# A change to a kernel

A Trainium2 kernel in raw Bass. Each change is traced through the code before it is run; then its result is given, and at the end why.

## The inputs

From the reference program:

~~~python
D_MODEL = 2048
BATCH = 1
SEQ = 128
DEPTH = 2
DEC_BATCH = 1
DEC_SEQ = 256
PAST_LEN = 128
GRID_W = 64
HEAD_DIM = 64
ATTN_W = D_MODEL // 2
N_HEADS = ATTN_W // HEAD_DIM
N_KV_HEADS = 4
GQA_GROUP = N_HEADS // N_KV_HEADS
KV_W = N_KV_HEADS * HEAD_DIM
POOL_W = D_MODEL // 4
POOL_WINDOWS = (2, 4, 8, 16)
POOL_GROUPS = len(POOL_WINDOWS)
POOL_GW = POOL_W // POOL_GROUPS
CONV_W = D_MODEL // 4
CONV_K = 31
MIX_W = ATTN_W + POOL_W + CONV_W
IN_W = ATTN_W + 2 * KV_W + POOL_W + 2 * CONV_W
WINDOW = 128
BLOCK = 128
D_FF = 4 * D_MODEL
ROPE_BASE = 10000.0
EPS = 1e-6
NEG = -1e30
kernel_name = 'hybrid_pool_swa_conformer_flow_step'
_drawn_inputs = setup_inputs
def setup_inputs(seed: int = 0) -> dict:
    key = jax.random.key(seed)
    ks = jax.random.split(key, 24)
    def nrm(k, shape, scale):
        return jax.random.normal(k, shape, jnp.float32) * scale
    return {
        'x_prompt': nrm(ks[0], (BATCH, SEQ, D_MODEL), 1.0),
        'x_sample': nrm(ks[1], (DEC_BATCH, DEC_SEQ, D_MODEL), 1.0),
        'cache_k': nrm(ks[2], (DEC_BATCH, DEPTH, PAST_LEN, N_KV_HEADS, HEAD_DIM), 1.0),
        'cache_v': nrm(ks[3], (DEC_BATCH, DEPTH, PAST_LEN, N_KV_HEADS, HEAD_DIM), 1.0),
        'c': nrm(ks[4], (DEC_BATCH, D_MODEL), 1.0),
        'c_ctx': nrm(ks[5], (D_MODEL,), 1.0),
        'w_ada': nrm(ks[6], (DEPTH, D_MODEL, 6 * D_MODEL), D_MODEL ** -0.5),
        'b_ada': nrm(ks[7], (DEPTH, 6 * D_MODEL), 0.02),
        'g_pre1': 1.0 + nrm(ks[8], (DEPTH, D_MODEL), 0.02),
        'g_post1': 1.0 + nrm(ks[9], (DEPTH, D_MODEL), 0.02),
        'g_pre2': 1.0 + nrm(ks[10], (DEPTH, D_MODEL), 0.02),
        'g_post2': 1.0 + nrm(ks[11], (DEPTH, D_MODEL), 0.02),
        'w_in': nrm(ks[12], (DEPTH, D_MODEL, IN_W), D_MODEL ** -0.5),
        'sink': nrm(ks[13], (DEPTH, N_HEADS), 0.5),
        'w_pool': nrm(ks[14], (DEPTH, POOL_GROUPS, POOL_GW, POOL_GW), POOL_GW ** -0.5),
        'pool_scale': 1.0 + nrm(ks[15], (DEPTH, POOL_W), 0.1),
        'conv_dw': nrm(ks[16], (DEPTH, CONV_K, CONV_W), CONV_K ** -0.5),
        'conv_b': nrm(ks[17], (DEPTH, CONV_W), 0.02),
        'conv_ln_g': 1.0 + nrm(ks[18], (DEPTH, CONV_W), 0.02),
        'conv_ln_b': nrm(ks[19], (DEPTH, CONV_W), 0.02),
        'w_conv_pw': nrm(ks[20], (DEPTH, CONV_W, CONV_W), CONV_W ** -0.5),
        'w_out': nrm(ks[21], (DEPTH, MIX_W, D_MODEL), MIX_W ** -0.5),
        'w_mlp1': nrm(ks[22], (DEPTH, D_MODEL, D_FF), D_MODEL ** -0.5),
        'w_mlp2': nrm(ks[23], (DEPTH, D_FF, D_MODEL), D_FF ** -0.5),
    }
def setup_inputs(seed=0):
    import zlib
    import numpy as np
    out = dict(_drawn_inputs(seed))
    spreads = {}
    factors = {'g_pre1': 2.946,
     'g_post1': 4.326,
     'g_pre2': 4.622,
     'g_post2': 4.843,
     'sink': 64.0,
     'conv_b': 7.116,
     'conv_ln_g': 8.0,
     'conv_ln_b': 8.0,
     'cache_k': 8.0,
     'cache_v': 8.0}
    for name, (base, spread) in spreads.items():
        noise = np.random.default_rng([zlib.crc32(name.encode()), seed]).standard_normal(out[name].shape)
        drawn = base * np.exp(spread * noise) if base else spread * noise
        out[name] = __import__('jax').numpy.asarray(drawn.astype(out[name].dtype))
    for name, factor in factors.items():
        out[name] = (out[name] * factor).astype(out[name].dtype)
    return out
~~~

## The kernel

This version passes the check below. Parts that the changes do not touch are left out, as marked.

~~~python
from contextlib import ExitStack
import concourse.bass as bass
from concourse import mybir
F32 = mybir.dt.float32
F32R = mybir.dt.float32r
ALU = mybir.AluOpType
ACT = mybir.ActivationFunctionType
AX_X = mybir.AxisListType.X
P = 128
D = 2048
DEPTH = 2
CTX, LAT = 128, 256
TOK = CTX + LAT
GROUPS = ((0, 0, CTX), (1, CTX, TOK))
DT = D // P
# ... lines 16 to 18 left out
TAPS = 31
# ... lines 20 to 23 left out
Q0, K0, V0, PU0, CA0, CG0 = 0, 8, 10, 12, 16, 20
SLOTS = 4
UC = 256
CHUNK = 8
CHUNKS = D_FF // P // CHUNK
NC = 512
TT = TOK // P
# ... lines 31 to 35 left out
B_LAYER = B_MLP + CHUNKS * B_CHUNK
ADA_BLOCKS = 5 * D // UC
ADA_WIDE = 6 * D // NC
MODS_END = (ADA_BLOCKS, ADA_BLOCKS + ADA_WIDE)
# ... lines 40 to 46 stand in the diff
def half_of_quad(layer, lo):
    return {k: 2 * s + h for s in range(len(WIDE_BLOCKS[layer][lo])) for h, k in enumerate(WIDE_QUADS[s])}
def turn_of_quad(layer, lo):
    return {WIDE_TURNS[s]: s for s in range(len(WIDE_BLOCKS[layer][lo]))}
# ... lines 51 to 59 stand in the diff
BANK_SUM, BANK_VAR = 4, 5
BANK_ACC, BANK_ADA = 4, 7
MOD = 256
TURN_BANKS = (0, 1, 4, 5)
G_PRE1, G_POST1, G_PRE2, G_POST2 = 0, 16, 32, 48
POOL_S, CONV_B, LN_G, LN_B = 64, 68, 72, 76
# ... lines 66 to 71 stand in the diff
    return range(*done)
def place(n):
    return (n + 2) % 4
def group(t):
    return min(t, 1)
class Chain:
# ... lines 78 to 85 left out
    def link(self, instruction):
        self.wait(self.mark(instruction))
def backbone(nc, x_prompt, x_sample, cache_k, cache_v, c, c_ctx, w_ada, b_ada, g_pre1, g_post1, g_pre2,
# ... lines 89 to 91 left out
    with ctx:
# ... lines 93 to 98 left out
        def at(name, shape, dt, offset):
            return nc.alloc_sbuf_tensor_at(name, [P, *shape], dt, offset=base + offset)
# ... lines 101 to 114 left out
        full = new("full", [DT, TOK])
# ... lines 116 to 122 left out
        ones = new("ones", [P])
        fold = new("fold", [32])
        sel = fold[:, 0:2]
        cond = new("cond", [DT, 32])
        folded = cond[:, :, 2:4].rearrange("p n g -> p g n")
        mods = new("mods", [DEPTH, 6 * DT, 2])
        sums_at = top[0]
        ada_sums = new("ada_sums", [2, NC])
        rstd = at("rstd", [TOK], F32, sums_at)
# ... lines 132 to 135 left out
        pb = new("pb", [DEPTH, 6 * DT])
        pc = new("pc", [DEPTH, 4 * TAPS])
        coef = new("coef", [4, DT, 2])
        sinks = new("sinks", [DEPTH, HEADS])
        nsinks = new("nsinks", [DEPTH, HEADS])
        small = new("small", [6, 2, 2])
        row_max, nbias, sink_in, sink_e, row_sum, rden = (small[:, i, :, :] for i in range(6))
# ... lines 143 to 150 stand in the diff
        ck = at("ck", [256], F32, t_off(prob_n + 4 * LAT))
        k_out = at("k_out", [256], F32, t_off(prob_n + 4 * LAT + 256))
# ... lines 153 to 159 stand in the diff
        prob = at("prob", [2, 2, TOK], F32, t_off(0))
        prob_t = at("prob_t", [2, 3, 256], F32, t_off(prob_n))
        mix_t = at("mix_t", [2, TT, NC], F32, t_off(2 * prob_n))
        pool_a = at("pool_a", [4, POOL_PAD], F32, z_at + 4 * 16 * TOK)
        edge = at("edge", [4, 2, 2, P_HALF], F32, z_at + 4 * (16 * TOK + 4 * POOL_PAD))
        pool_b = at("pool_b", [TOK + 96], F32, z_at + 4 * 22 * TOK)
        assert 4 * POOL_PAD + 128 <= 6 * TOK and POOL_PAD <= TOK + 96
        kd = at("kd", [KV_HEADS, 512], F32, z_at + 4 * 16 * TOK)
        vt = at("vt", [4, 256], F32, z_at + 4 * (16 * TOK + 2048))
        facc = at("facc", [4, TT, NC], F32, z_at)
        gated = at("gated", [TT, NC], F32, z_at + 4 * 20 * TOK)
# ... lines 171 to 173 left out
        ss_f = at("ss_f", [TT, 4], F32, stats_at)
        ss_x = at("ss_x", [TT, 4], F32, stats_at + 64)
        sum_f = at("sum_f", [TT], F32, stats_at + 128)
        sum_x = at("sum_x", [TT], F32, stats_at + 160)
        std_f = at("std_f", [TT], F32, stats_at + 192)
        std_x = at("std_x", [TT], F32, stats_at + 224)
        inv_f = at("inv_f", [TT], F32, stats_at + 256)
        inv_x = at("inv_x", [TT], F32, stats_at + 288)
        rows = at("rows", [6, P], F32, z_at + 4 * 16 * TOK)
        cond_t = at("cond_t", [2, 2 * DT], F32, z_at + 4 * 18 * TOK)
        c_rows = at("c_rows", [P], F32, z_at + 4 * 19 * TOK)
        ps = ctx.enter_context(nc.psum_tensor("ps", [P, 8, 512], F32))
        def sems(names):
            return [sem(n) for n in names.split()]
        raw_landed = [sem(f"raw_landed{s}") for s in range(SLOTS)]
        ada_landed = [sem(f"ada_landed{s}") for s in range(SLOTS)]
        hi_ready, lo_ready, unit_used, acc_free = sems("hi_ready lo_ready unit_used acc_free")
        acc_done, acc_added, side_done, side_free = sems("acc_done acc_added side_done side_free")
        f_done, f_added, f_squared, gate_ready, gate_done, coefs_ready = sems(
            "f_done f_added f_squared gate_ready gate_done coefs_ready")
        sum_f_ready, std_f_ready, x_squared, sum_x_ready, std_x_ready, xn_ready = sems(
            "sum_f_ready std_f_ready x_squared sum_x_ready std_x_ready xn_ready")
        xt_ready, full_act, full_dve, norm_hi, norm_lo = sems("xt_ready full_act full_dve norm_hi norm_lo")
        x0_squared, x0_var, x0_std, x0_ready = sems("x0_squared x0_var x0_std x0_ready")
        ada_used, ada_copied, ada_turned, mods_ready, sums_flipped, sums_folded = sems(
            "ada_used ada_copied ada_turned mods_ready sums_flipped sums_folded")
        rows_landed, sinks_landed, consts_ready = sems("rows_landed sinks_landed consts_ready")
        prompt_landed, sample_landed = sems("prompt_landed sample_landed")
        rows_turned, cond_raw, cond_sig, cond_ready, x_turned, x_copied = sems(
            "rows_turned cond_raw cond_sig cond_ready x_turned x_copied")
        x_updated, full_ready, h_hi_ready, h_ready = sems("x_updated full_ready h_hi_ready h_ready")
        conv_w_landed, pads_ready, sig_ready, conv_ready, ln_sum, cen_ready, csq_ready, csq_used = sems(
            "conv_w_landed pads_ready sig_ready conv_ready ln_sum cen_ready csq_ready csq_used")
        glu_ready, edge_landed = sems("glu_ready edge_landed")
        masks_ready = sem("masks_ready")
# ... lines 209 to 216 stand in the diff
        y_stored, c_landed, c_turned = sems("y_stored c_landed c_turned")
        dve_chain, pool_chain = sems("dve_chain pool_chain")
        def quad(layer, phase):
            return layer * Q_LAYER + phase
        def blk(layer, phase):
            return layer * B_LAYER + phase
        def per_token(t, n, lo=0, hi=TOK):
            return t[:, lo:hi].unsqueeze(1).to_broadcast([P, n, hi - lo])
        def wide(w, j):
            return w[:, j % 4, :, :].rearrange("p a b -> p (a b)").rearrange("p (k n) -> p k n", k=2)
        def tokens(t):
            return slice(P * t, P * t + P)
        block = ctx.enter_context(nc.Block())
        @block.sync
        def _(sp):
            def load_unit(j, q, src, wait=True):
                if wait:
                    sp.wait_ge(lo_ready, 4 * q + j - 3)
                sp.dma_start(raw[:, j % 4, :, :], src).then_inc(raw_landed[j % 4], 16)
            def load_wide(j, q, w, layer, row, col):
                sp.wait_ge(lo_ready, 4 * q + j - 3)
                src = w[layer, bass.ds(row, 2 * P), bass.ds(col, NC)].rearrange("(k p) n -> p k n", p=P)
                sp.dma_start(wide(raw, j), src).then_inc(raw_landed[j % 4], 16)
            def load_ada(layer, m, j, wait=True):
# ... lines 241 to 243 left out
                src = w_ada[layer, 512 * j:512 * j + 512, bass.ds(m * UC, UC)]
                sp.dma_start(ada_raw[:, j, :, :], src.rearrange("(k p) n -> p k n", p=P)).then_inc(ada_landed[j], 16)
            def load_ada_wide(layer, lo, i, b, j):
                sp.wait_ge(ada_used, wide_before(layer, lo, i, 0) * 8 + (4 * (ADA_BLOCKS + b) + j - 3))
                of, begin, step = WIDE_BLOCKS[layer][lo][b // 2]
                src = w_ada[of, 1024 * (b % 2) + 2 * P * j:1024 * (b % 2) + 2 * P * j + 2 * P, bass.ds(i * (step * NC) + begin * NC, NC)]
                sp.dma_start(wide(ada_raw, j), src.rearrange("(k p) n -> p k n", p=P)).then_inc(ada_landed[j], 16)
# ... lines 251 to 257 left out
            for g, w in enumerate((c_ctx, c[0])):
                sp.dma_start(c_rows[DT * g:DT * g + DT, :], w.rearrange("(t p) -> t p", p=P)).then_inc(c_landed, 16)
# ... lines 260 to 263 left out
            for j in range(4):
                load_unit(j, 0, part(w_in, 0, 512 * j, CA0 * P), wait=False)
# ... lines 266 to 323 left out
            for t in range(TT):
                for half in range(2):
                    sp.wait_ge(x_updated, 36 + 4 * t + 2 * half + 2)
                    cols = slice(D // 2 * half, D // 2 * half + D // 2)
                    sp.dma_start(outs[t][:, cols], x[:, t, cols]).then_inc(y_stored, 16)
            sp.wait_ge(y_stored, 16 * 2 * TT)
        @block.gpsimd
        def _(pool):
            chain = Chain(pool, pool_chain)
            nc.gpsimd.memset(ones[:, :], 1.0).then_inc(consts_ready, 1)
            nc.gpsimd.memset(cond[:, :, :], 0.0).then_inc(consts_ready, 1)
            chain.link(nc.gpsimd.memset(ident[:, :], 0.0))
            chain.link(nc.gpsimd.memset(fold[:, :], 0.0))
            for i in range(4):
                chain.link(nc.gpsimd.affine_select(out=fold[:, :], in_=fold[:, :], compare_op=ALU.not_equal, fill=1.0,
# ... lines 339 to 341 left out
            for layer in range(DEPTH):
                if layer == 0:
                    pool.wait_ge(h_ready, 8)
                else:
# ... lines 346 to 354 stand in the diff
                    nc.gpsimd.affine_select(out=masks[:, i, :], in_=masks[:, i, :], compare_op=ALU.is_ge,
                                            fill=-1e30 / SCALE, base=0, pattern=[[2 * i - 1, P]],
                                            channel_multiplier=1 - 2 * i).then_inc(masks_ready, 1)
# ... lines 358 to 360 left out
                nc.gpsimd.memset(pool_a[:, :, P_HALF + CTX:POOL_LAT], 0.0)
                nc.gpsimd.memset(pool_a[:, :, POOL_LAT + LAT:POOL_PAD], 0.0)
                pool.wait_ge(acc_free, blk(layer, 6))
                nc.gpsimd.tensor_copy(pool_a[:, :, P_HALF:P_HALF + CTX], z[:, PU0:PU0 + 4, 0:CTX])
                chain.link(nc.gpsimd.tensor_copy(pool_a[:, :, POOL_LAT:POOL_LAT + LAT], z[:, PU0:PU0 + 4, CTX:TOK]))
                pool.wait_ge(edge_landed, 16 * (layer + 1))
                for g, w in enumerate(POOL_WINDOWS):
                    here, there, span = pool_a[:, g, :], pool_b[:, 0:POOL_PAD], 1
                    while span < w:
                        n = POOL_PAD - 2 * span + 1
                        chain.link(nc.gpsimd.tensor_tensor(there[:, 0:n], here[:, 0:n], here[:, span:span + n], ALU.add))
                        here, there, span = there, here, 2 * span
                    if g % 2 == 0:
                        chain.link(nc.gpsimd.tensor_copy(pool_a[:, g, 0:n], pool_b[:, 0:n]))
                    for s, (start, length) in enumerate(((P_HALF, CTX), (POOL_LAT, LAT))):
                        for e, off in enumerate((0, length - P_HALF)):
                            a = start + off - w // 2
                            chain.link(nc.gpsimd.tensor_tensor(pool_a[:, g, a:a + P_HALF], pool_a[:, g, a:a + P_HALF],
                                                               edge[:, g, s, e, :], ALU.mult))
                nc.gpsimd.memset(pool_b[:, 0:1], 0.0).then_inc(pool_summed, 1)
                pool.wait_ge(csq_used, layer + 1)
                pool.dma_start(cos_t[:, :], rope_cos).then_inc(rope_landed, 16)
                pool.dma_start(sin_t[:, :], rope_sin).then_inc(rope_landed, 16)
                pool.dma_start(ck[:, :], cache_k[0, layer].rearrange("t h d -> t (h d)")).then_inc(rope_landed, 16)
                pool.wait_ge(conv_act, layer + 1)
                pool.dma_start(vt[:, 3, :], cache_v[0, layer].rearrange("t h d -> t (h d)")).then_inc(cachev_landed, 16)
                pool.wait_ge(v_ready, 2 * (layer + 1))
                pool.dma_start(new_k[0, layer].rearrange("t h d -> t (h d)"), k_out[:, :]).then_inc(kv_out, 16)
                pool.dma_start(new_v[0, layer].rearrange("t h d -> t (h d)"), vt[:, 0, :]).then_inc(kv_out, 16)
                done = layer * LAST
                def normalise(s):
                    n, k = (TOK if STEPS[s][1] else CTX), s % 2
                    pool.wait_ge(rden_ready, done + s + 1)
                    nc.gpsimd.tensor_tensor(prob[:, k, :, 0:n], prob[:, k, :, 0:n], rden[:, k, :].unsqueeze(2).to_broadcast([P, 2, n]),
                                            ALU.mult).then_inc(pn_ready, 1)
                def out_low(s):
                    pair, what = STEPS[s]
                    pool.wait_ge(o_hi, done + s + 1)
                    nc.gpsimd.tensor_tensor(h_lo[:, pair, tokens(what)], o_sb[:, s % 2, :], h_hi[:, pair, tokens(what)].bitcast(F32),
                                            ALU.subtract).then_inc(o_done, 1)
# ... lines 401 to 409 left out
        def _(act):
# ... lines 411 to 516 left out
            for layer in range(DEPTH):
# ... lines 518 to 520 left out
                nc.scalar.activation(z[:, CG0:CG0 + 4, :], z[:, CG0:CG0 + 4, :], ACT.Sigmoid).then_inc(sig_ready, 1)
                for k, tile in enumerate((PU0, K0, Q0)):
                    eight_units(quad(layer, Q_IN + 4) + k * 2, two_out(tile))
                def center_squares():
                    act.wait_ge(cen_ready, layer + 1)
                    nc.scalar.activation(centered_sq[:, :, :], act_in[:, :, :], ACT.Square).then_inc(csq_ready, 1)
                def ln_root():
                    act.wait_ge(lnv_ready, layer + 1)
                    nc.scalar.activation(rstd[:, :], rstd[:, :], ACT.Sqrt).then_inc(lnstd_ready, 1)
                def silu_gate():
                    act.wait_ge(ln_ready, layer + 1)
                    act.wait_ge(pooled, layer + 1)
                    nc.scalar.activation(z[:, CG0:CG0 + 4, :], act_in[:, :, :], ACT.Sigmoid).then_inc(silu_sig, 1)
# ... lines 534 to 538 left out
                act.wait_ge(kv_turned, layer + 1)
                act.wait_ge(conv_act, layer + 1)
                nc.scalar.activation(vt[:, 0:2, :], ps[:, 4, :].rearrange("p (b n) -> p b n", n=256), ACT.Copy)
                nc.scalar.activation(vt[:, 2, :], ps[:, 5, 0:256], ACT.Copy).then_inc(v_ready, 1)
                nc.scalar.activation(k_out[:, :], ps[:, 5, 256:512], ACT.Copy).then_inc(v_ready, 1)
# ... lines 544 to 547 left out
                def exps(s):
                    pair, what = STEPS[s]
                    n, k = (TOK if what else CTX), s % 2
# ... lines 551 to 562 left out
                def side_copy(n, t):
                    if t < 2:
                        act.wait_ge(side_done, 8 * layer + 2 * n + t + 1)
                    else:
                        act.wait_ge(unit_used, 4 * (quad(layer, Q_OUT) + n) + 4)
                    if n == 2 and t == 0:
                        act.wait_ge(kv_out, 32 * (layer + 1))
                    dst = facc[:, place(n), t, :] if n < 2 else mix_t[:, n - 2, t, :]
                    nc.scalar.activation(dst, ps[:, BANK_ACC + t, :], ACT.Copy).then_inc(side_free, 1)
                def side_high(u):
                    q, j = quad(layer, Q_OUT) + u // 4, u % 4
                    act.wait_ge(unit_used, 4 * q + j + 1)
                    w_high(j, q + 1)
                for i in range(LAST + 4):
                    if i >= 4:
# ... lines 578 to 593 stand in the diff
                        act.wait_ge(unit_used, 4 * q + j + 1)
                        w_high(j, q + 1)
                    for t in range(TT):
                        square_f(2 * layer, n, t)
# ... lines 598 to 631 left out
        def _(dve):
# ... lines 633 to 636 left out
            def w_low(j, q):
                dve.wait_ge(hi_ready, 4 * q + (j + 1))
                nc.vector.tensor_tensor(w_lo[:, j % 4, :, :], raw[:, j % 4, :, :], w_hi[:, j % 4, :, :].bitcast(F32),
                                        ALU.subtract).then_inc(lo_ready, 1)
# ... lines 641 to 671 left out
            def gate_f(r, n, t):
# ... lines 673 to 677 left out
                src = facc[:, place(n), t, :]
                nc.vector.tensor_tensor(src if n < 3 else gated[:, t, :], src, ps[:, 2 * (n % 2) + group(t), :],
                                        ALU.mult).then_inc(gate_done, 1)
            def sum_squares_f(r, t):
                dve.wait_ge(f_squared, 12 * r + 9 + t + 1)
                chain.link(nc.vector.reduce_sum(inv_f[:, t:t + 1], ss_f[:, t, :], AX_X))
                nc.vector.tensor_scalar(sum_f[:, t:t + 1], inv_f[:, t:t + 1], 1.0 / D, EPS, ALU.mult, ALU.add).then_inc(sum_f_ready, 1)
            def update_x(r, t):
# ... lines 686 to 688 left out
                for n in range(4):
                    cols = slice(NC * n, NC * n + NC)
                    src = facc[:, place(n), t, :] if n < 3 else gated[:, t, :]
                    nc.vector.scalar_tensor_tensor(out=x[:, t, cols], in0=src, scalar=inv_f[:, t:t + 1], in1=x[:, t, cols],
                                                   op0=ALU.mult, op1=ALU.add).then_inc(x_updated, 1)
            def sum_squares_x(r, t):
                dve.wait_ge(x_squared, 12 * r + 4 * t + 4)
                chain.link(nc.vector.reduce_sum(inv_x[:, t:t + 1], ss_x[:, t, :], AX_X))
                nc.vector.tensor_scalar(sum_x[:, t:t + 1], inv_x[:, t:t + 1], 1.0 / D, EPS, ALU.mult, ALU.add).then_inc(sum_x_ready, 1)
            def scale_x(p, t, signal):
                for half in range(2):
                    a = place(2 * half)
                    src = x[:, t, D // 2 * half:D // 2 * half + D // 2].rearrange("p (a b) -> p a b", b=NC)
                    nc.vector.tensor_scalar(facc[:, a:a + 2, t, :], src, inv_x[:, t:t + 1], None, ALU.mult).then_inc(signal, 1)
# ... lines 703 to 714 left out
            def norm_low(p, t, g):
                dve.wait_ge(norm_hi, 12 * (p - 1) + 4 * t + g + 1)
                kts = slice(4 * g, 4 * g + 4)
                nc.vector.tensor_tensor(h_lo[:, kts, tokens(t)], full[:, kts, tokens(t)], h_hi[:, kts, tokens(t)].bitcast(F32),
                                        ALU.subtract).then_inc(norm_lo, 1)
# ... lines 720 to 757 left out
            def scale_coef(k, layer, sc, g0):
                nc.vector.scalar_tensor_tensor(out=coef[:, k, :, :], in0=mods[:, layer, sc:sc + DT, :], scalar=1.0,
                                               in1=gain(k, layer, g0), op0=ALU.add, op1=ALU.mult).then_inc(coefs_ready, 1)
            def gate_coef(k, layer, g, g0):
                nc.vector.tensor_tensor(coef[:, k, :, :], mods[:, layer, g:g + DT, :], gain(k, layer, g0), ALU.mult).then_inc(coefs_ready, 1)
            dve.wait_ge(c_turned, 1)
            nc.vector.tensor_copy(cond_t[:, 0, :], ps[:, BANK_SUM, 0:2 * DT]).then_inc(cond_raw, 1)
# ... lines 765 to 769 left out
            dve.wait_ge(x0_squared, TT)
            nc.vector.tensor_scalar(sum_x[:, :], ss_x[:, :, 0], 1.0 / D, EPS, ALU.mult, ALU.add).then_inc(x0_var, 1)
# ... lines 772 to 781 left out
            chain.link(nc.vector.tensor_scalar(nsinks[:, :, :], sinks[:, :, :], -1.0, None, ALU.mult))
# ... lines 783 to 789 left out
            with dve.Fori(0, 8) as i:
# ... lines 791 to 794 left out
                chain.link(nc.vector.scalar_tensor_tensor(
                    out=coef[:, 0, bass.ds(i * 2, 2), :], in0=mods[:, 0, bass.ds(i * 2 + SC1, 2), :], scalar=1.0,
                    in1=pa[:, 0, bass.ds(i * 2 + G_PRE1, 2)].unsqueeze(2).to_broadcast([P, 2, 2]), op0=ALU.add, op1=ALU.mult))
                for t in range(2):
                    for g, a, b in GROUPS:
                        last = nc.vector.tensor_scalar(full[:, bass.ds(i * 2 + t, 1), a:b], full[:, bass.ds(i * 2 + t, 1), a:b],
                                                       coef[:, 0, bass.ds(i * 2 + t, 1), g], mods[:, 0, bass.ds(i * 2 + t, 1), g],
                                                       ALU.mult, ALU.add)
                last.then_inc(full_ready, 1)
                dve.wait_ge(h_hi_ready, i + 1)
                nc.vector.tensor_tensor(h_lo[:, bass.ds(i * 2, 2), :], full[:, bass.ds(i * 2, 2), :],
                                        h_hi[:, bass.ds(i * 2, 2), :].bitcast(F32), ALU.subtract).then_inc(h_ready, 1)
            chain.n = n0 + 8
            for layer in range(DEPTH):
                first = layer == 0
# ... lines 810 to 824 stand in the diff
                    else:
                        op = nc.vector.tensor_scalar(out, src, w, pa[:, layer, CONV_B + t:CONV_B + t + 1], ALU.mult, ALU.add)
                    marks.append(chain.mark(op))
                    if c == 4 * TAPS - 1:
                        chain.wait(chain.n)
                        nc.vector.memset(row_max[:, 0, :], 0.0).then_inc(conv_ready, 1)
                for i in range(3):
                    before, after = ada_pair(0, i * 2 + ADA_QKV) if first else ({}, {})
                    for j in range(8):
                        after[j] = [lambda c=c: tap(c) for c in taps_at(8 * i + j)] + list(after.get(j, []))
                    eight_units(quad(layer, Q_IN + 4) + i * 2, before, after)
                def pool_means():
                    dve.wait_ge(pool_summed, layer + 1)
                    for g, w in enumerate(POOL_WINDOWS):
                        for start, a, b in ((P_HALF, 0, CTX), (POOL_LAT, CTX, TOK)):
                            o = start - w // 2
                            last = nc.vector.scalar_tensor_tensor(out=z[:, PU0 + g, a:b], in0=pool_a[:, g, o:o + b - a], scalar=1.0 / w,
                                                                  in1=z[:, PU0 + g, a:b], op0=ALU.mult, op1=ALU.subtract)
                    last.then_inc(pooled, 1)
# ... lines 844 to 852 stand in the diff
                def layer_norm():
                    dve.wait_ge(lnstd_ready, layer + 1)
                    chain.link(nc.vector.reciprocal(rstd[:, :], rstd[:, :]))
                    chain.link(nc.vector.tensor_tensor(act_in[:, :, :], act_in[:, :, :], per_token(rstd, 4), ALU.mult))
                    for t in range(4):
                        last = nc.vector.tensor_scalar(act_in[:, t, :], act_in[:, t, :], pa[:, layer, LN_G + t:LN_G + t + 1],
                                                       pa[:, layer, LN_B + t:LN_B + t + 1], ALU.mult, ALU.add)
                    last.then_inc(ln_ready, 1)
                def silu():
                    dve.wait_ge(silu_sig, layer + 1)
                    nc.vector.tensor_tensor(act_in[:, :, :], act_in[:, :, :], z[:, CG0:CG0 + 4, :], ALU.mult).then_inc(conv_act, 1)
                swap = [p ^ 16 for p in range(32)]
                def rope(a, b, scratch):
                    zz, rr = z[:, a:b, CTX:TOK], scratch[:, 0:b - a, :]
                    return (lambda: chain.link(nc.vector.stream_shuffle(rr, zz, swap)),
                            lambda: chain.link(nc.vector.tensor_tensor(rr, rr, per_token(sin_t, b - a, 0, LAT), ALU.mult)),
                            lambda: chain.link(nc.vector.tensor_tensor(zz, zz, per_token(cos_t, b - a, 0, LAT), ALU.mult)),
                            lambda: chain.link(nc.vector.tensor_tensor(zz, zz, rr, ALU.add)))
                def pool_low():
                    for g in range(4):
                        dve.wait_ge(pool_hi, 4 * layer + g + 1)
                        nc.vector.scalar_tensor_tensor(out=h_lo[:, 8 + g, :], in0=ps[:, g, 0:TOK],
                                                       scalar=pa[:, layer, POOL_S + g:POOL_S + g + 1],
                                                       in1=h_hi[:, 8 + g, :].bitcast(F32), op0=ALU.mult, op1=ALU.subtract).then_inc(pool_done, 1)
                kdv = kd[:, :, :].rearrange("p (t s) n -> p t s n", s=2)
                def rope_keys():
                    dve.wait_ge(rope_landed, 48 * (layer + 1))
                    for op in rope(K0, K0 + 2, rot):
                        op()
# ... lines 882 to 904 stand in the diff
                dve.wait_ge(masks_ready, 2 * (layer + 1))
                done = layer * LAST
                def stats(s):
# ... lines 908 to 910 left out
                    n = TOK if what else CTX
                    if what:
                        m = ps[:, 0:2, (P if what == 1 else 0):][:, :, 0:P]
                        chain.link(nc.vector.tensor_tensor(m, m, masks[:, what - 1, :].unsqueeze(1).to_broadcast([P, 2, P]), ALU.add))
                    chain.link(nc.vector.reduce_max(row_max[:, k, :], ps[:, 0:2, 0:n], AX_X))
                    chain.link(nc.vector.scalar_tensor_tensor(out=nbias[:, k, :], in0=row_max[:, k, :], scalar=-SCALE,
                                                              in1=nsinks[:, layer, 2 * pair:2 * pair + 2], op0=ALU.mult, op1=ALU.min))
                    nc.vector.tensor_tensor(sink_in[:, k, :], nbias[:, k, :], sinks[:, layer, 2 * pair:2 * pair + 2], ALU.add).then_inc(nb_ready, 1)
                def denominator(s):
                    k = s % 2
                    dve.wait_ge(p_ready, done + s + 1)
                    chain.link(nc.vector.tensor_tensor(row_sum[:, k, :], row_sum[:, k, :], sink_e[:, k, :], ALU.add))
# ... lines 923 to 938 left out
                for i in range(LAST + 4):
# ... lines 940 to 949 left out
                    if i == 2:
                        dve.wait_ge(kv_out, 32 * (layer + 1))
# ... lines 952 to 961 left out
                    if i == 8:
                        nc.vector.memset(rstd[:, 2 * P:2 * P + 1], 0.0).then_inc(kd_ready, 1)
# ... lines 964 to 983 left out
                def hidden_low(tile, n):
                    dve.wait_ge(hidh_ready, n + 1)
                    nc.vector.tensor_tensor(hid_lo[:, bass.ds(tile, 2), :], z[:, 18:20, :], hid_hi[:, bass.ds(tile, 2), :].bitcast(F32),
                                            ALU.subtract).then_inc(hid_ready, 1)
                def ada_products(lo, i, b, j, mark0):
# ... lines 989 to 993 left out
                    for o in range(4):
                        k, g = divmod(o, 2)
                        out, src, by = ada_sums[:, g, :], wide(ada_raw, j)[:, k, :], cond[:, 8 * (b % 2) + 2 * j + k, g:g + 1]
# ... lines 997 to 1083 left out
        def _(pe):
# ... lines 1085 to 1200 left out
            nc.tensor.transpose(ps[:, BANK_SUM, 0:2 * DT], c_rows[0:2 * DT, :], ident[0:2 * DT, 0:2 * DT]).then_inc(c_turned, 1)
# ... lines 1202 to 1224 left out
            for layer in range(DEPTH):
# ... lines 1226 to 1229 left out
                else:
                    with pe.Fori(0, 2) as i:
                        two_blocks(quad(layer, Q_IN) + i * 2, blk(layer, B_IN) + i * 2, None, lambda j: h_wait(2 * layer, j))
                with pe.Fori(0, 3) as i:
# ... lines 1234 to 1242 stand in the diff
                    for t in range(4):
                        last = nc.tensor.matmul(ps[:, BANK_VAR, 0:TOK], ones[:, :], centered_sq[:, t, :], start=t == 0, stop=t == 3)
                    last.then_inc(csq_used, 1)
                two_blocks(quad(layer, Q_IN + 10), blk(layer, B_IN + 10), ADA_QKV + 6 if first else None,
                           after={2: ln_sums, 4: ln_squares})
                pe.wait_ge(lnv_ready, layer + 1)
                for i in range(2):
# ... lines 1250 to 1252 left out
                    last = nc.tensor.transpose(ps[:, 5, 256 + P * i:256 + P * i + P], z[:, K0 + i, 0:P], ident[:, :])
                last.then_inc(kv_turned, 1)
# ... lines 1255 to 1259 left out
                pe.wait_ge(rope_landed, 48 * (layer + 1))
# ... lines 1261 to 1263 left out
                last.then_inc(ck_turned, 1)
                pe.wait_ge(conv_act, layer + 1)
                for t in range(4):
                    pe.wait_ge(pool_done, 4 * layer + t + 1)
                    for k in range(4):
                        last = nc.tensor.matmul(ps[:, t, 0:TOK], pw_w[:, k, P * t:P * t + P], act_in[:, k, :], start=k == 0, stop=k == 3)
# ... lines 1270 to 1305 left out
                def side_piece(c):
                    u, t = divmod(c, TT)
                    q, j = quad(layer, Q_OUT) + u // 4, u % 4
                    if t == 0:
                        pe.wait_ge(lo_ready, 4 * q + (j + 1))
                    if j == 0 and u:
                        pe.wait_ge(side_free, 12 * layer + 3 * (u // 4 - 1) + t + 1)
                    last = unit_tok(j, q, 8 + 2 * j, h_hi, h_lo, t, j == 0, j == 3)
                    if t == 2:
                        last.then_inc(unit_used, 1)
                    elif j == 3:
                        last.then_inc(side_done, 1)
                def step(i):
                    what, m = i % 3, ADA_MIX + 2 * (i // 3)
                    if i == 12:
                        pe.wait_ge(kd_ready, 2 * layer + 2)
                    ada = first and i < ADA_STEPS
                    if i < LAST:
# ... lines 1324 to 1330 stand in the diff
                            ada_turn(m)
                    if 2 <= i < LAST + 2:
                        turn(i - 2)
# ... lines 1334 to 1340 stand in the diff
                            ada_unit(m + 1, 0)
                        if ada and what == 2:
# ... lines 1343 to 1351 stand in the diff
                def out_before(n, j):
                    if n == 0:
                        if j < 3:
# ... lines 1355 to 1444 left out
~~~

## The check

Each version is built for the chip and then run in the instruction-level simulator with its race detector on. The run must end, and the outputs must be finite and agree with the reference within bounds. A version can fail by a data race, a semaphore race, a deadlock, NaN or inf, wrong values, a read of memory that it has not written, or a refusal by the build. The simulator fills memory that was never written with NaN and refuses most reads of bytes that still belong to an earlier tile.

## Change 1, to the kernel above

~~~diff
--- before.py
+++ after.py
@@ -40,7 +40,7 @@
 SH1, SC1, G1, SH2, SC2, G2 = (DT * i for i in range(6))
 ADA_CU, ADA_QKV, ADA_MIX = 16, 20, 28
 PARTS = ((0, 4), (4, 7))
-WIDE_QUADS = ((1, 2), (3, 5), (6, 7))
+WIDE_QUADS = ((1, 2), (3, 4), (6, 7))
 WIDE_TURNS = (2, 5, 7)
 WIDE_BLOCKS = ({0: ((0, 20, 1), (1, 0, 2), (1, 1, 2)), 4: ((1, 8, 3), (1, 9, 3), (1, 10, 3))},
                {0: ((1, 20, 1),), 4: ()})
@@ -51,9 +51,8 @@
 def wide_before(layer, lo, i, slot):
     return i * len(WIDE_BLOCKS[layer][lo]) + (ADA_WIDE * layer + 3 * lo * (1 - layer) + slot)
 C_HALF = TAPS // 2
-CONV_PAD = C_HALF + CTX + 2 * C_HALF + LAT + C_HALF
-CONV_LAT = CTX + 2 * C_HALF
-CONV_OUT = CONV_LAT + LAT
+CONV_BLOCK = P + 2 * C_HALF
+CONV_PAD = TT * CONV_BLOCK
 P_HALF = max(POOL_WINDOWS) // 2
 POOL_PAD = P_HALF + CTX + 2 * P_HALF + LAT + P_HALF
 POOL_LAT = P_HALF + CTX + 2 * P_HALF
@@ -66,6 +65,7 @@
 ROWS_A = 80
 STEPS = [(pair, what) for pair in range(HEADS // 2) for what in range(3)]
 LAST = len(STEPS)
+AHEAD = 4
 ADA_STEPS = 3 * (ADA_BLOCKS - ADA_MIX) // 2
 def taps_at(u):
     done = [min(4 * TAPS, -(-4 * TAPS * max(v, 0) // CONV_UNITS)) for v in (u, u + 1)]
@@ -143,8 +143,8 @@
         def t_off(n):
             return t_at + 4 * n
         prob_n = 2 * 2 * TOK
-        glu = at("glu", [4, CONV_PAD], F32, t_off(0))
-        conv = at("conv", [4, CONV_OUT], F32, t_off(4 * CONV_PAD))
+        glu = at("glu", [4, TT, CONV_BLOCK], F32, t_off(0))
+        conv = at("conv", [4, TOK], F32, t_off(4 * CONV_PAD))
         centered_sq = at("centered_sq", [4, TOK], F32, t_off(4 * CONV_PAD))
         act_in = at("act_in", [4, TOK], F32, t_off(0))
         rot = at("rot", [4, LAT], F32, t_off(prob_n))
@@ -153,7 +153,7 @@
         cos_t = at("cos_t", [LAT], F32, t_off(2 * prob_n))
         sin_t = at("sin_t", [LAT], F32, t_off(2 * prob_n + LAT))
         o_pw = 2 * prob_n + 512
-        assert 4 * CONV_PAD + 4 * CONV_OUT <= o_pw and o_pw + 2560 <= DT * TOK
+        assert 4 * CONV_PAD + 4 * TOK <= o_pw and o_pw + 2560 <= DT * TOK
         pw_w = at("pw_w", [4, 512], F32, t_off(o_pw))
         pool_w = at("pool_w", [4, P], F32, t_off(o_pw + 2048))
         rot2 = at("rot2", [4, LAT], F32, t_off(o_pw))
@@ -209,8 +209,8 @@
         lnv_ready, lnstd_ready, ln_ready, silu_sig, conv_act, pw_ready, pw_hi, pw_done = sems(
             "lnv_ready lnstd_ready ln_ready silu_sig conv_act pw_ready pw_hi pw_done")
         pool_summed, pooled, pool_mm, pool_hi, pool_done = sems("pool_summed pooled pool_mm pool_hi pool_done")
-        rope_landed, cachev_landed, kv_turned, v_ready, ck_turned, kd_ready, kv_out = sems(
-            "rope_landed cachev_landed kv_turned v_ready ck_turned kd_ready kv_out")
+        rope_landed, cachev_landed, kv_turned, v_ready, ck_turned, ck_taken, kd_ready, kv_out = sems(
+            "rope_landed cachev_landed kv_turned v_ready ck_turned ck_taken kd_ready kv_out")
         s_ready, nb_ready, s_read, p_ready, rden_ready, pn_ready, t_ready, pt_ready, o_ready, o_taken, o_hi, o_done = sems(
             "s_ready nb_ready s_read p_ready rden_ready pn_ready t_ready pt_ready o_ready o_taken o_hi o_done")
         relu_ready, sqh_ready, hidh_ready, hid_ready, facc_zero = sems("relu_ready sqh_ready hidh_ready hid_ready facc_zero")
@@ -346,9 +346,10 @@
                     pool.wait_ge(norm_lo, 12 * 2 * layer)
                 pool.dma_start(pw_w[:, :, :], w_conv_pw[layer].rearrange("(k p) n -> p k n", p=P)).then_inc(conv_w_landed, 16)
                 pool.dma_start(pool_w[:, :, :], w_pool[layer].rearrange("g c d -> c g d")).then_inc(conv_w_landed, 16)
-                nc.gpsimd.memset(glu[:, :, 0:C_HALF], 0.0).then_inc(pads_ready, 1)
-                nc.gpsimd.memset(glu[:, :, C_HALF + CTX:C_HALF + CONV_LAT], 0.0).then_inc(pads_ready, 1)
-                nc.gpsimd.memset(glu[:, :, C_HALF + CONV_OUT:CONV_PAD], 0.0).then_inc(pads_ready, 1)
+                nc.gpsimd.memset(glu[:, :, 0, 0:C_HALF], 0.0).then_inc(pads_ready, 1)
+                nc.gpsimd.memset(glu[:, :, 0, C_HALF + P:CONV_BLOCK], 0.0).then_inc(pads_ready, 1)
+                nc.gpsimd.memset(glu[:, :, 1, 0:C_HALF], 0.0).then_inc(pads_ready, 1)
+                nc.gpsimd.memset(glu[:, :, 2, C_HALF + P:CONV_BLOCK], 0.0).then_inc(pads_ready, 1)
                 pool.wait_ge(mods_ready, ADA_CU if layer == 0 else MODS_END[1])
                 chain.link(nc.gpsimd.memset(masks[:, :, :], 0.0))
                 for i in range(2):
@@ -578,16 +579,16 @@
                         out_high(i - 4)
                     if i and i % 3 == 0 and i <= LAST:
                         u = 2 * (i // 3) - 1
-                        if u % 4 == 3:
-                            side_copy(u // 4, 2)
                         side_high(u)
                     if i < LAST:
                         exps(i)
                         if i % 3 == 1:
                             side_high(2 * (i // 3))
-                        if i % 6 == 5:
+                        if i % 6 == 3:
                             side_copy(i // 6, 0)
                             side_copy(i // 6, 1)
+                        if i % 6 == 4:
+                            side_copy(i // 6, 2)
                 for n in range(3):
                     q = quad(layer, Q_OUT + 4) + n
                     for j in range(4):
@@ -810,15 +811,18 @@
                 with dve.Fori(0, 2) as i:
                     eight_units(quad(layer, Q_IN) + i * 2, *(ada_pair(0, i * 2 + ADA_CU) if first else ()))
                 dve.wait_ge(sig_ready, layer + 1)
-                dve.wait_ge(pads_ready, 3 * (layer + 1))
-                chain.link(nc.vector.tensor_tensor(glu[:, :, C_HALF:C_HALF + CTX], z[:, CA0:CA0 + 4, 0:CTX], z[:, CG0:CG0 + 4, 0:CTX], ALU.mult))
-                chain.link(nc.vector.tensor_tensor(glu[:, :, C_HALF + CONV_LAT:C_HALF + CONV_OUT], z[:, CA0:CA0 + 4, CTX:TOK],
-                                                   z[:, CG0:CG0 + 4, CTX:TOK], ALU.mult))
+                dve.wait_ge(pads_ready, 4 * (layer + 1))
+                for block_, first_token, last_token, offset in ((0, 0, CTX, C_HALF), (1, CTX, CTX + P + C_HALF, C_HALF),
+                                                                (2, CTX + P - C_HALF, TOK, 0)):
+                    span = slice(first_token, last_token)
+                    chain.link(nc.vector.tensor_tensor(glu[:, :, block_, offset:offset + last_token - first_token],
+                                                       z[:, CA0:CA0 + 4, span], z[:, CG0:CG0 + 4, span], ALU.mult))
                 nc.vector.memset(row_max[:, 0, :], 0.0).then_inc(glu_ready, 1)
                 marks = []
                 def tap(c):
                     k, t = divmod(c, 4)
-                    src, out, w = glu[:, t, k:k + CONV_OUT], conv[:, t, :], pc[:, layer, c:c + 1]
+                    src, out = glu[:, t, :, k:k + P], conv[:, t, :].rearrange("p (b n) -> p b n", n=P)
+                    w = pc[:, layer, c:c + 1]
                     if k:
                         chain.wait(marks[c - 4])
                         op = nc.vector.scalar_tensor_tensor(out=out, in0=src, scalar=w, in1=out, op0=ALU.mult, op1=ALU.add)
@@ -844,9 +848,7 @@
                 def center():
                     dve.wait_ge(ln_sum, layer + 1)
                     chain.link(nc.vector.tensor_scalar(rstd[:, :], ps[:, BANK_SUM, 0:TOK], 1.0 / 512, None, ALU.mult))
-                    nc.vector.tensor_tensor(act_in[:, :, 0:CTX], conv[:, :, 0:CTX], per_token(rstd, 4, 0, CTX), ALU.subtract)
-                    nc.vector.tensor_tensor(act_in[:, :, CTX:TOK], conv[:, :, CONV_LAT:CONV_OUT], per_token(rstd, 4, CTX, TOK),
-                                            ALU.subtract).then_inc(cen_ready, 1)
+                    nc.vector.tensor_tensor(act_in[:, :, :], conv[:, :, :], per_token(rstd, 4), ALU.subtract).then_inc(cen_ready, 1)
                 def variance():
                     dve.wait_ge(csq_used, layer + 1)
                     nc.vector.tensor_scalar(rstd[:, :], ps[:, BANK_VAR, 0:TOK], 1.0 / 512, EPS, ALU.mult, ALU.add).then_inc(lnv_ready, 1)
@@ -882,23 +884,25 @@
                 def copy_keys():
                     for a in range(2):
                         for b in range(2):
-                            nc.vector.tensor_copy(kdv[64 * b:64 * b + 64, :, a, 0:TOK], z[64 * a:64 * a + 64, K0:K0 + 2, :])
+                            last = nc.vector.tensor_copy(kdv[64 * b:64 * b + 64, :, a, 0:TOK], z[64 * a:64 * a + 64, K0:K0 + 2, :])
+                    last.then_inc(kd_ready, 1)
+                def copy_cached_keys():
+                    dve.wait_ge(ck_turned, layer + 1)
+                    for a in range(2):
+                        for b in range(2):
+                            last = nc.vector.tensor_copy(kdv[64 * b:64 * b + 64, :, a, TOK:512],
+                                                         ps[64 * a:64 * a + 64, 6, 0:256].rearrange("p (t n) -> p t n", n=P))
+                    last.then_inc(ck_taken, 1)
                 before, after = ada_pair(0, ADA_QKV + 6) if first else ({}, {})
                 for j in range(8):
                     after[j] = [lambda c=c: tap(c) for c in taps_at(24 + j)] + list(after.get(j, []))
                 for j, f in ((3, center), (4, pool_means), (5, variance), (6, layer_norm), (7, silu)):
                     before[j] = list(before.get(j, [])) + [f]
-                after[7] = list(after[7]) + [pool_low, rope_keys, copy_keys]
+                after[7] = list(after[7]) + [pool_low, copy_cached_keys, rope_keys, copy_keys]
                 eight_units(quad(layer, Q_IN + 10), before, after)
                 for op in rope(Q0, Q0 + 4, rot):
                     op()
                 late_rope = rope(Q0 + 4, Q0 + 8, rot2)
-                dve.wait_ge(ck_turned, layer + 1)
-                for a in range(2):
-                    for b in range(2):
-                        last = nc.vector.tensor_copy(kdv[64 * b:64 * b + 64, :, a, TOK:512],
-                                                     ps[64 * a:64 * a + 64, 6, 0:256].rearrange("p (t n) -> p t n", n=P))
-                last.then_inc(kd_ready, 1)
                 for t in range(4):
                     dve.wait_ge(pw_hi, 4 * layer + t + 1)
                     nc.vector.tensor_tensor(h_lo[:, 12 + t, :], ps[:, t, 0:TOK], h_hi[:, 12 + t, :].bitcast(F32), ALU.subtract).then_inc(pw_done, 1)
@@ -1234,9 +1238,8 @@
                     two_blocks(quad(layer, Q_IN + 4) + i * 2, blk(layer, B_IN + 4) + i * 2, i * 2 + ADA_QKV if first else None)
                 def ln_sums():
                     pe.wait_ge(conv_ready, layer + 1)
-                    for a, b, src in ((0, CTX, 0), (CTX, TOK, CONV_LAT)):
-                        for t in range(4):
-                            last = nc.tensor.matmul(ps[:, BANK_SUM, a:b], ones[:, :], conv[:, t, src:src + b - a], start=t == 0, stop=t == 3)
+                    for t in range(4):
+                        last = nc.tensor.matmul(ps[:, BANK_SUM, 0:TOK], ones[:, :], conv[:, t, :], start=t == 0, stop=t == 3)
                     last.then_inc(ln_sum, 1)
                 def ln_squares():
                     pe.wait_ge(csq_ready, layer + 1)
@@ -1324,7 +1327,8 @@
                         scores(i)
                         if ada and what != 1:
                             ada_unit(m + what // 2, what // 2)
-                        side_piece(2 * i)
+                        if 2 * i + AHEAD < 48:
+                            side_piece(2 * i + AHEAD)
                         if ada and what != 1:
                             ada_unit(m + what // 2, 1 + what // 2)
                         if ada and what == 1:
@@ -1334,7 +1338,8 @@
                     if ada and what != 1:
                         ada_unit(m + what // 2, 2 + what // 2)
                     if i < LAST:
-                        side_piece(2 * i + 1)
+                        if 2 * i + 1 + AHEAD < 48:
+                            side_piece(2 * i + 1 + AHEAD)
                         if ada and what == 0:
                             ada_unit(m, 3)
                         if ada and what == 1:
@@ -1343,9 +1348,12 @@
                             ada_turn(m + 1)
                     if i >= 3:
                         mix(i - 3)
+                pe.wait_ge(v_ready, 2 * (layer + 1))
+                pe.wait_ge(ck_taken, layer + 1)
+                for piece in range(AHEAD):
+                    side_piece(piece)
                 pe.wait_ge(kd_ready, 2 * layer + 1)
                 pe.wait_ge(pw_done, 4 * (layer + 1))
-                pe.wait_ge(v_ready, 2 * (layer + 1))
                 pe.wait_ge(cachev_landed, 16 * (layer + 1))
                 for i in range(LAST):
                     step(i)
~~~

### Trace

1. Hunks in diff order.
   - `WIDE_QUADS`: slot 1 moves from quads (3,5) to (3,4).
   - `CONV_BLOCK` = 158, `CONV_PAD` = 474; `CONV_LAT` and `CONV_OUT` go.
   - `AHEAD` = 4.
   - `glu` becomes [4,3,158], `conv` [4,384]; the size assert changes.
   - New semaphore `ck_taken`.
   - Pool: four pad memsets, `pads_ready` 4 per layer.
   - Act: `side_copy` moves to i%6 of 3 and 4.
   - DVE: three glu products, a new `tap`, one-piece `center`, `copy_cached_keys` moved before `rope_keys`, `kd_ready` on `copy_keys`.
   - PE: `ln_sums` in one group; side pieces run four ahead (banks 4 to 6), four of them before `step(0)`.

2. Space in the t region, in floats. `glu` takes 0..1896 and `conv` 1896..3432. `o_pw` = 2*1536+512 = 3584, so the assert holds and `pw_w` is untouched. `conv` reaches into `cos_t` (3072..3328) and `sin_t` (from 3328). Their DMAs follow `pool.wait_ge(csq_used, layer + 1)`, after PE has read `centered_sq`, and Act wrote that only after `center` had read `conv`. `act_in` (0..1536) covers only `glu`, whose taps finish before `conv_ready`.

3. Is every glu element written? Block 0: pad 0..15, tokens 0..128 at 15..143, pad 143..158. Block 1: pad 0..15, tokens 128..271 (143 of them) at 15..158. Block 2: tokens 241..384 at 0..143, pad 143..158. The four memsets are exactly the four pads. Block 1's right halo is latent tokens 256..271 and block 2's left halo is 241..256, the true neighbours. The context boundary has zeros on both sides. No hole.

4. Taps. k=0 reads 0..128; k=30 reads 30..158, ending at the block edge. Source [P,3,128] matches `conv[:, t, :]` split into three blocks of 128. The k=0 tap overwrites, later ones accumulate after `marks[c - 4]`. `pads_ready` reaches 4 then 8, as waited. All three products are chain-linked before `glu_ready` and the first tap.

5. `ln_sums` now writes 384 fp32 columns of bank 4, 1536 bytes, one start and one stop. The Trainium skill's PSUM page limits a matmul output to one 2 KiB bank; this fits. `center` subtracts `per_token(rstd, 4)` of shape [P,4,384] from matching operands, after a chained write of `rstd`.

6. Can `copy_cached_keys` deadlock DVE? It waits `ck_turned`. PE raises that after `rope_landed`, which needs `csq_used` and Pool's work, all past. `pool_low`, just before, already needs PE past its last `two_blocks`. PE's next printed waits are `conv_act` and `pool_done`, both signalled earlier by DVE. No printed cycle. PE lines 1255 to 1263 are partly hidden.

7. Does the cached-key copy clobber live data? `kd` is z floats 6144..8192, over `pool_a`, `edge` and tiles 16 to 21.3. `pool_means` and `silu` ran earlier on DVE, and Pool signalled `pool_summed` after its edge products. `vt` starts at 8192. `kd_ready` still gets two increments per layer, on `copy_keys` and at i == 8, matching waits 2*layer+1 and +2. The cached copies precede `copy_keys` on the strict FIFO of VectorE, and PE also waits `ck_taken`.

8. Early side pieces 0 to 3 are (u,t) = (0,0), (0,1), (0,2), (1,0), writing banks 4, 5, 6, 4. Banks 4 and 5 held V and K transposes, which Act read before `v_ready` 2. Bank 6 held cached keys, which DVE read before `ck_taken`. Both waits stand first. Operands are h tiles 8..11; the pw loop waited `pool_done` up to 4*layer+4. Tiles 12 onward are first read at piece 6, in step 1, after the `pw_done` wait. Every piece 0..47 is issued once: four before, then 2i+4 and 2i+5 up to i = 21.

9. Bank reuse. For u=3, pieces 9, 10, 11 fall in steps 2, 3, 3. Act at i=3 copies t=0 and 1, `side_done` 1 and 2; at i=4 it copies t=2 on `unit_used`. Piece 12 in step 4 waits `side_free` 1, piece 13 waits 2, piece 14 in step 5 waits 3. Act reaches each after `exps(3)` or `exps(4)`, whose scores PE has already issued. Middle: pieces 21..23 in steps 8, 9, 9, copies at 9 and 10, piece 24 in step 10. Last: pieces 45..47 in steps 20, 21, 21, copies at 21 and 22 with n=3. Twelve increments per layer, same order.

10. Copy destinations, now two iterations earlier. n=0 writes facc slot 2, z floats 3072..4608, which are K and V. The V and context-K transposes ended before `kv_turned`; rope and `copy_keys` precede the `nb_ready` that `exps(3)` needs. n=1 at i=9 takes the PU tiles, whose pool means are long folded into h. n=2 at i=15 writes `mix_t`, over `rot2` and `cos_t`. The late rope appears done by the i == 8 signal, which PE awaits at step 12, before the scores for i=15. These are ordered.

11. Could weights arrive too late for the lead? Unit u is wanted at PE step about 1.5u-2. Act makes its high part in `side_high(u-4)`: u=4 at i=1 against step 4; u=5 at i=3 against step 5; u=15 at i=18 against step 20. Act has no need of the later step. DVE's low part and SP's load order are in omitted lines; the initial quad's low halves cannot be placed exactly either. The printed pace leaves at least two steps.

12. Wide quads. `half_of_quad` now gives {1:0, 2:1, 3:2, 4:3, 6:4, 7:5}. Slot 1's turn stays at quad 5, after both halves and before slot 2 begins at 6. Half order is unchanged, so the `ada_used` arithmetic in `load_ada_wide` holds. The consumers are hidden, but the maps derive from the same constant.

13. Weighing. No printed line yields a race, unwritten read or wrong index. The riskiest new access is side piece 2 writing bank 6 ahead of the attention steps, closed by `pe.wait_ge(ck_taken, layer + 1)`. Residual risk is a deadlock through the hidden DVE low-half order. The forecast is a pass.

Verdict before the run: it passes the check (chance of passing: 77 in 100).

### Result

The version failed with a data race.

~~~text
RaceCondition: Single-core race (core 0)
WRITE(kd_95) without proper synchronization with prior op READ(z_52) which is DVE instruction #2212, but this WRITE is only synchronized with DVE instructions through #2210.
Prior Instruction I-9034 : DVE TensorTensor wait:S[silu_sig]>=2 out=[dt.float32@act_in_80_set:[[1536, 128], [1, 1536]]] in=[dt.float32@act_in_80_set:[[1536, 128], [1, 1536]], dt.float32@z_52_set+7680:[[9216, 128], [1, 1536]]] op=AluOpType.mult  update:S[conv_act]++1
Current Instruction I-9048 : DVE TensorCopy out=[dt.float32@kd_95_set+896:[[2048, 64], [1024, 2], [1, 128]]] in=[dt.float32@ps_set+265216:[[4096, 64], [1, 256]]] 
~~~

## Trying a fix

The current operation is a `copy_cached_keys` write at `kd` offset 896, that is a = 1. Its two runs are `kd` floats 896..1024 and 1920..2048. `kd` starts at z float 6144, so the second is z 8064..8192, inside the gate tiles 7680..9216 that `silu` reads. That read is DVE #2212; the copy is ordered only through #2210. Queue order alone does not order them, and `ck_turned` is raised by PE before it waits for `conv_act`. Change 1's new `after[7]` list set this off: it puts the copy before `rope_keys`, whose chained operations still protect `copy_keys`. The repair must order `silu` before the copies. Waiting for its own `conv_act` does so and keeps the early copy; the a = 0 runs end at z 7680 and were safe.

~~~diff
--- before.py
+++ after.py
@@ -888,4 +888,5 @@
                     last.then_inc(kd_ready, 1)
                 def copy_cached_keys():
+                    dve.wait_ge(conv_act, layer + 1)
                     dve.wait_ge(ck_turned, layer + 1)
                     for a in range(2):
~~~

`silu` raises `conv_act` once per layer and stands before `copy_cached_keys` in the DVE stream, so the wait for layer + 1 covers the reported read and cannot block on later work. Counts and space stay unchanged. `pool_means` is already ordered through `pooled` and `silu_sig`, and `copy_keys` through the rope chain. The remaining risk is a second fault in the earlier side pieces or copies, or in the hidden low-half order; a pass is still the likelier outcome. Chance of passing: 83 in 100.

The patched version passed the check.

The run confirms that the wait removes the reported race and uncovers no second fault; the patched version was not run on a chip. It cures the fault by real order: DVE now starts the copies only after `silu` has completed. The two a = 0 copies wait too, without needing to. The early copy and the side-piece lead stay. Putting `copy_cached_keys` after `rope_keys` would also serve, with a later copy.

## Why change 1 failed

The checker orders two DVE instructions by a completion wait or an explicit drain, not by their place in the queue; its message shows that. In the passing kernel the cached copies came after `rope_keys` and the query rope, and each `chain.link` there waited for a DVE instruction later than `silu`.

On a chip probably only the checker objects: the Trainium skill's PSUM page makes the queue strict FIFO, and on its VectorE page one intervening op removed the measured read-after-write hazard. Here the four `pool_low` ops and two copies intervene. Applying this to a write after a read is an inference; it was not run on a chip.

The trace in hindsight. Step 7 went wrong. It placed `kd` over "tiles 16 to 21.3", so it had the overlap with `CG0` = 20, but closed on "`pool_means` and `silu` ran earlier on DVE". Program order was taken for completion. The code itself links dependent DVE ops with `chain.link`, and `silu` ends in a bare `then_inc(conv_act, 1)` with no DVE wait on it before the copies.

Step 6 looked at the same neighbours for deadlock only. It named PE's later `conv_act` wait without noticing that `ck_turned`, raised before it, does not carry `silu`'s completion in layer 1, where the race was reported. Listing the waits that the old position inherited from the rope links would have shown the loss. Step 13 repeated the error in "No printed line yields a race": the printed lines hold both the overlap and the missing wait, which the patched version supplies. Steps 3, 8 and 9 hold.

To carry over. When a DVE write is moved ahead of chained ops in raw Bass, list every earlier DVE access to the aliased bytes, and find for each a completion wait, or an explicit drain behind it, that still precedes the write; queue order does not satisfy this checker.
